# A change to a kernel

A Trainium2 kernel in raw Bass. Each change is traced through the code before it is run; then its result is given, and at the end why.

## The inputs

From the reference program:

~~~python
D_MODEL = 1024
BATCH = 1
SEQ = 128
DEPTH = 1
DEC_BATCH = 1
DEC_SEQ = 512
PAST_LEN = 256
GRID_W = 64
N_HEADS = 8
KV_HEADS = 2
Q_PER_KV = N_HEADS // KV_HEADS
HEAD_DIM = 64
ATTN_WIDTH = N_HEADS * HEAD_DIM
KV_WIDTH = KV_HEADS * HEAD_DIM
Q_BLOCK = 128
ROPE_THETA = 10000.0
ROPE_PAIRS = HEAD_DIM // 4
R_HEADS = 8
R_HEAD_DIM = 64
R_WIDTH = R_HEADS * R_HEAD_DIM
DECAY_RANK = 64
ICLR_RANK = 64
GATE_RANK = 128
R_IN_WIDTH = 3 * R_WIDTH + DECAY_RANK + ICLR_RANK + GATE_RANK
IN_WIDTH = ATTN_WIDTH + 2 * KV_WIDTH + R_IN_WIDTH + 2 * D_MODEL
D_FF = 2816
N_MOD = 6
NORM_EPS = 1e-6
GN_EPS = 64e-5
DECAY_OFFSET = 0.5
kernel_name = "hybrid_dit_attn_rwkv7_prefix_step"
~~~

The reference program's inputs, by name, type and shape:

~~~text
x_prompt: float32 [1, 128, 1024]
x_sample: float32 [1, 512, 1024]
cache_k: float32 [1, 1, 2, 256, 64]
cache_v: float32 [1, 1, 2, 256, 64]
state_rwkv: float32 [1, 1, 2, 8, 64, 64]
c: float32 [1, 1024]
c_ctx: float32 [1024]
w_ada: float32 [1, 1024, 6144]
b_ada: float32 [1, 6144]
norm1_g: float32 [1, 1024]
w_in: float32 [1, 1024, 4608]
q_norm_g: float32 [1, 64]
k_norm_g: float32 [1, 64]
rwkv_conv: float32 [1, 3, 1792]
rwkv_w0: float32 [1, 2, 512]
rwkv_w2: float32 [1, 2, 64, 512]
rwkv_a0: float32 [1, 2, 512]
rwkv_a2: float32 [1, 2, 64, 512]
rwkv_g2: float32 [1, 128, 512]
rwkv_k_k: float32 [1, 512]
rwkv_k_a: float32 [1, 512]
rwkv_r_k: float32 [1, 8, 64]
rwkv_ln_g: float32 [1, 512]
rwkv_ln_b: float32 [1, 512]
w_attn_br: float32 [1, 512, 1024]
w_rwkv_br: float32 [1, 512, 1024]
w_out: float32 [1, 1024, 1024]
norm2_g: float32 [1, 1024]
ffn_up: float32 [1, 1024, 5632]
ffn_conv: float32 [1, 3, 5632]
ffn_down: float32 [1, 2816, 1024]
final_norm_g: float32 [1024]
~~~

## The kernel

This version passes the check below. Parts that the changes do not touch are left out, as marked.

~~~python
from contextlib import ExitStack
import numpy as np
import concourse.bass as bass
from concourse import mybir
ALU = mybir.AluOpType
ACT = mybir.ActivationFunctionType
F32 = mybir.dt.float32
F32R = mybir.dt.float32r
I32 = mybir.dt.int32
AX = mybir.AxisListType.X
ds = bass.ds
P = 128
# ... lines 13 to 15 left out
LAT, CTX = 512, 128
# ... lines 17 to 29 left out
LEVELS = (2, 4, 8, 16)
CH = 64
QK = 2 * 2 * 768 + 2 * 4 * LAT
QA = QK + 2 * P + 7 * 2 * 192
NC = T // CH
NG = 5
# ... lines 36 to 40 left out
    at, n = {}, 0
# ... lines 42 to 44 left out
        at[name] = n
        n += w
    return at, n
def const_columns():
    at, n = {}, 0
    for name, w in (("ident", P), ("sel", 2), ("blk", P), ("rot", P), ("i64", CH), ("mar", 4 * CH), ("near", 2 * CH),
                    ("lev", len(LEVELS) * 2 * CH), ("last", 2 * CH), ("reset", T), ("cos", LAT), ("sin", LAT),
                    ("heads", 8)):
        at[name] = n
        n += w
    return at, n
def constants():
    at, n = const_columns()
# ... lines 58 to 73 left out
    put("i64", np.concatenate([np.eye(CH)] * 2))
    r, c = i[:, None] % CH, np.arange(CH)[None, :]
    put("mar", np.stack([np.stack([r < c, r <= c], 1), np.stack([r > c, r >= c], 1)], 1) * 1.0)
    put("near", np.stack([(r // 2 == c // 2) & (r < c), (r // 2 == c // 2) & (r > c)], 1) * 1.0)
    def half(a, m):
        return a % (2 * m) >= m
    lev = []
    for m in LEVELS:
        same = r // (2 * m) == c // (2 * m)
        lev.append(np.stack([same & half(r, m) & ~half(c, m), same & ~half(r, m) & half(c, m)], 1))
    put("lev", np.stack(lev, 1) * 1.0)
    put("last", np.stack([~half(r, 32) & half(c, 32), half(r, 32) & ~half(c, 32)], 1) * 1.0)
    put("reset", np.broadcast_to((np.arange(T) % CH != 0) * 1.0, (P, T)))
    f32 = np.float32
    row = np.repeat(np.arange(LAT // 64), 64).astype(f32)
# ... lines 89 to 94 left out
class Steps:
# ... lines 96 to 103 left out
    def last(self, ins):
        self.need(self.do(ins))
    def enter(self, i, per):
        self.before, self.per = self.n + 0, per
# ... lines 108 to 112 left out
def build(nc, io):
# ... lines 114 to 128 left out
    def sb(name, shape, dt=F32):
        n = 4 * int(np.prod(shape[1:]))
        t = nc.alloc_sbuf_tensor_at(name, shape, dt, offset=spot[0])
        spot[0] += (n + 31) // 32 * 32
        assert spot[0] <= top, (name, spot[0])
        return t
    def sem(name):
        return ctx.enter_context(nc.semaphore(name))
    ps = ctx.enter_context(nc.psum_tensor("ps", [P, 8, 512], F32))
    psf = ps[:, :, :].rearrange("p b n -> p (b n)")
    def bank(b, n=512, off=0):
        return psf[:, b * 512 + off:b * 512 + off + n]
# ... lines 141 to 158 left out
    whi, wlo = zip(*[[sb(f"{name}{s}", [P, WEL], F32R) for name in ("whi", "wlo")] for s in range(2)])
# ... lines 160 to 188 left out
    def attention_inputs(at, name):
# ... lines 190 to 192 left out
        k, q0, q1, kc, v = (qa[:, a:b] for a, b in zip(edges, edges[1:]))
# ... lines 194 to 211 left out
    pt = [sb(f"pt{s}", [P, 6, LAT]) for s in range(2)]
    cdiag = [pt[s][:, 4, :].rearrange("p (t n) -> p t n", t=4) for s in range(2)]
    rden = pt[1][:, 3, :]
    nmax = sb("nmax", [P, 40])
    den, lnd, nlse = (sb(name, [P, 32]) for name in ("den", "log_den", "neg_lse"))
    lse_hi = sb("lse_hi", [P, 32], F32R)
    lse_cols = sb("lse_columns", [P, 4, 64])
    early_tb = spot[0]
    spot[0] = raw_at
    q2f = [sb(f"q_and_lse{s}", [P, 4, LAT]) for s in range(2)]
    assert spot[0] == ring_at
    q2 = [q[:, :, :].bitcast(F32R) for q in q2f]
    aout = raw[0][:, :].rearrange("p (j n) -> p j n", j=4)
    assert early_tb + 24 * T <= qa_used_at
    spot[0] = h_end
    ar0 = sb("ar0", [P, 2, NC, 2, CH])
    ksum = [sb(f"ksum{s}", [P, T]) for s in range(2)]
    late_tb = spot[0]
    assert late_tb <= qa_at
    spot[0] = qa_at
    uc = [sb(f"uc{s}", [P, 3, T]) for s in range(2)]
    kt = [sb(f"kt{s}", [P, 2, T]) for s in range(2)]
    last_tb = spot[0]
    spot[0] += 4 * T
    bt = [sb(f"bt{s}", [P, 2, T]) for s in range(2)]
    ecs = [sb(f"ecs{s}", [P, 2, 3 * NC]) for s in range(2)]
    ex = [sb(f"ex{s}", [P, 2 * 3 * NC]) for s in range(2)]
    kfc = [sb(f"kfc{s}", [P, 2]) for s in range(2)]
    ar = [ar0, sb("ar1", [P, 2, NC, 2, CH])]
    hpw = [sb(f"hpw{s}", [P, 4 * P]) for s in range(2)]
# ... lines 242 to 247 stand in the diff
        out = []
        for j in range(9):
            if it:
                spot[0] = early_tb + 4 * T * j if j < 6 else last_tb if j == 8 else late_tb + (4 * ESIZE + 31) // 32 * 32 * (j - 6)
            elif j == 0:
                spot[0] = after_ring
            out.append(sb(f"tb{it}_{j}", [P, ESIZE if j in (6, 7) else T]))
            assert it or spot[0] <= norm_end
        return out
    tbs = [temporaries(it) for it in range(2)]
    spot[0] = ring_at
    akm, abm, bkt, rm = ([[], []] for _ in range(4))
    for g in (1, 0):
        for name, made in (("akm", akm), ("abm", abm), ("bkt", bkt)):
            for s in range(2):
                made[s].insert(0, sb(f"{name}{s}_{g}", [P, 2, 2, 2, CH]))
        if g:
            tm = [sb(f"tm{s}", [P, 2, 2, CH]) for s in range(2)]
# ... lines 266 to 277 stand in the diff
    spot[0] = ring_half
    ep = [[ysum[s][:, :, :].rearrange("p t n -> p (t n)")] + [sb(f"ep{s}_{j}", [P, T]) for j in range(1, 4)] for s in range(2)]
    spot[0] = qa_used_at
    bhi, blo = (sb(name, [P, 6, TP], F32R) for name in ("branch_hi", "branch_lo"))
    blo67 = [sb(f"branch_lo{k}", [P, TP], F32R) for k in (6, 7)]
    staged = [b[:, :].bitcast(F32) for b in blo67]
    gld_at = 8 * 18132
    assert spot[0] <= gld_at
    spot[0] = after_ring
    bhi67 = [sb(f"branch_hi{k}", [P, TP], F32R) for k in (6, 7)]
    bhi, blo = ([b[:, k, :] for k in range(6)] + [x[:, :] for x in more] for b, more in ((bhi, bhi67), (blo, blo67)))
    assert spot[0] <= after_ring + 2 * 2592
    spot[0] = gld_at
    gld = [sb(f"gld{s}", [P, 2, TP]) for s in range(2)]
    m1 = [sb(f"m1_{s}", [P, TP]) for s in range(2)]
    m2 = [sb(f"m2_{s}", [P, TP]) for s in range(2)]
    mhi = [sb(f"mhi{k}", [P, TP], F32R) for k in range(KD)]
    mlo = [sb(f"mlo{k}", [P, TP], F32R) for k in range(KD)]
    adl = [sb("adl0", [P, KD, 512])]
    adrow = [sb(f"adrow{s}", [P, 512]) for s in range(2)]
    assert spot[0] <= top, spot[0]
    spot[0] = norm_end
    x1 = sb("x1", [P, KD, TP])
    x1_end = spot[0]
    adl.append(sb("adl1", [P, KD, 512]))
    assert spot[0] <= gld_at
    spot[0] = x1_end
    h2hi = [sb(f"h2hi{k}", [P, TP], F32R) for k in range(KD)]
    h2lo = [sb(f"h2lo{k}", [P, TP], F32R) for k in range(KD)]
    af_at = spot[0]
# ... lines 308 to 329 left out
    i64 = cc("i64", CH)
    mar = cc("mar", 4 * CH).rearrange("p (d n) -> p d n", d=2)
    near = cc("near", 2 * CH).bitcast(I32).rearrange("p (d n) -> p d n", d=2)
    lev = cc("lev", len(LEVELS) * 2 * CH).bitcast(I32).rearrange("p (l d n) -> p l d n", l=len(LEVELS), d=2)
    last = cc("last", 2 * CH).bitcast(I32).rearrange("p (d n) -> p d n", d=2)
# ... lines 335 to 340 left out
        at = b * 512 + FLAT
# ... lines 342 to 346 left out
    def steps_of(ap, n=2):
        return ap.rearrange("p (d q n) -> p d q n", d=2, q=n)
# ... lines 349 to 377 left out
    rw_ld = [[sem(f"rwkv_loaded{it}_{s}") for s in range(2)] for it in range(2)]
# ... lines 379 to 381 left out
    pe_g = [sem(f"chunk_products{s}") for s in range(2)]
    dv_g = [sem(f"chunk_vector{s}") for s in range(2)]
    ac_g = [sem(f"chunk_scalar{s}") for s in range(2)]
    po_g = [sem(f"chunk_levels{s}") for s in range(2)]
# ... lines 386 to 409 left out
    LAGGED = ("P0", "U0", "S0", "Y0", "P1", "U1", "S1", "Y1")
    PE_ST = ["KB", "KA", "P0", "H1", "U0", "G1", "S0", "Y0", "H2", "G2", "P1", "H3", "U1", "G3", "S1", "Y1", "H4", "G4",
             "TR", "H5", "G5"]
    DV_ST = ["AB", "R0", "T0", "AK", "C1", "V1", "S0", "C2", "V2", "C3", "V3", "S1", "Y1", "C4", "V4", "V5"]
    AC_ST = ["P0", "H1", "U0", "H2", "P1", "H3", "U1", "Y1", "H4", "TR", "H5"]
    PO_ST = ["R0"]
    ADDED = (0, 3, 4)
    def in_order(names):
        for r in range(NG + 1):
            for name in names:
                g = r - (name in LAGGED)
                none = name == "S1" and g == NG - 1 or name == "Y1" and (
                    names is DV_ST and g not in ADDED or names is AC_ST and g in ADDED[1:])
                if 0 <= g < NG and not none:
# ... lines 424 to 427 left out
    for names in (PE_ST, DV_ST, AC_ST, PO_ST):
        COUNT[id(names)] = {stage: n + 1 for n, stage in enumerate(in_order(names))}
    def at_stage(names, it, g, name):
        count = COUNT[id(names)]
        return it * len(count) + count[g, name]
    def tile_of(g, d):
        return NT - 1 if g == 0 else g - 1 if d == 0 else NG - 1 - g
    def chunk_of(g, d, q):
        return 2 * tile_of(g, d) + (q if d == 0 else 1 - q)
# ... lines 437 to 439 left out
        at = 1024 * ((n + 1) % 3)
# ... lines 441 to 443 left out
    def columns_of(s, first, second, n=1):
        return ex[s][:, first:second + 1:second - first].unsqueeze(2).broadcast_to([P, 2, CH])
    @block.sync
    def _(sp):
# ... lines 448 to 470 left out
        for it in range(2):
            for s in range(2):
                sp.wait_ge(dv_g[s], at_stage(DV_ST, it, 0, "S1"))
# ... lines 474 to 526 left out
    def _(gp):
        phase_over(gp, 1)
        for kv in range(2):
            gp.dma_start(k2[:, kv, 512:768], ck_d[kv]).then_inc(cache_ld, 16)
        gp.dma_start(vo[:, 4:6, :, 64:128], cv_d.rearrange("p t (g n) -> p t g n", g=2)).then_inc(cache_ld, 16)
        for a in (0, 128):
            gp.memset(vo[:, :, :, a:a + 64].rearrange("p t g n -> p (t g) n"), 1.0).then_inc(ones_set, 1)
        for i in range(6):
            for s in range(2):
                gp.wait_ge(conv_done, 2 * i + s + 1)
                gp.dma_start(u_s[2 * i + s], uout[s][:, :]).then_inc(u_st[s], 16)
        gp.wait_ge(qst_done, 5)
        gp.dma_start(qa_s[:, 0:QK], qa_made[:, 0:QK]).then_inc(qa_st[0], 16)
        gp.dma_start(nk_d, qkv[:, 4, C0:C0 + CTX]).then_inc(kv_st, 16)
        gp.dma_start(nv_d, qkv[:, 5, C0:C0 + CTX]).then_inc(kv_st, 16)
        gp.dma_start(qc_s, qkv[:, 0:4, C0:C0 + CTX]).then_inc(qa_st[1], 16)
        gp.wait_ge(vt_copied, 1)
        gp.wait_ge(cache_ld, 48)
        gp.wait_ge(ones_set, 2)
        gp.dma_start(qa_s[:, QK:QA], qa_made[:, QK:QA]).then_inc(qa_st[1], 16)
        gp.wait_ge(kv_st, 32)
        gp.wait_ge(qa_st[0], 16)
        for s in range(2):
            gp.wait_ge(u_st[s], 16 * 6)
        gp.wait_ge(qa_st[1], 32)
        u_of = u_s.rearrange("(j h) p n -> h p j n", j=3)
        for s in range(2):
            gp.dma_start(hpw[s][:, :], hpw_d[s]).then_inc(rw_ld[0][s], 16)
            gp.dma_start(uc[s][:, :, :], u_of[s]).then_inc(rw_ld[0][s], 16)
        def presets(it, groups=range(NG)):
            for g, name, s in paired(PO_ST):
                if g not in groups:
                    continue
# ... lines 560 to 566 stand in the diff
                    gp.wait_ge(tile_done, 2 * BLK_BR)
                    presets(0, (0,))
                gp.wait_ge(tile_evac, 2 * i + s + 2 * (NBLK_U + NBLK_Q) + 3)
                gp.dma_start(gate_s[i, :, s, :], gout[s][:, :]).then_inc(g_st[s], 16)
        presets(0, range(1, NG))
        for s in range(2):
            gp.wait_ge(po_g[s], len(COUNT[id(PO_ST)]))
        for p in range(2):
            gp.memset(q2f[p][64:128], 0.0).then_inc(q2_zero, 1)
        gp.wait_ge(q2_zero, 2)
        for s in range(2):
            gp.wait_ge(g_st[s], 16 * NBLK_G)
        phase_over(gp, 2)
        phase_over(gp, 3)
        for s in range(2):
            gp.wait_ge(rw_st[s], 16)
            gp.dma_start(staged[s], br_s[s]).then_inc(b_ld[s], 16)
        for x in (bhi, blo):
            for k in range(4):
                for a, n in ((0, 1), (L0 + LAT, 1), (C0 + CTX, 2)):
                    gp.memset(x[k][:, a:a + n].bitcast(F32), 0.0).then_inc(pads_set, 1)
        gp.wait_ge(pads_set, 24)
        presets(1)
        gp.wait_ge(b_lo, 4)
        gp.wait_ge(pe_g[0], at_stage(PE_ST, 1, NG - 1, "Y1"))
        for f in range(KD):
            if f >= 2:
                gp.wait_ge(mf_done, f - 1)
            gp.dma_start(gld[f % 2][:, :, :], gate_s[f]).then_inc(gl_ld[f % 2], 16)
        gp.wait_ge(tile_done, 2 * BLK_OUT)
        gp.wait_ge(mf_done, KD)
# ... lines 598 to 600 left out
    def _(pe):
        def dense_tile(s, j, ks, xh, xl, outs, width, stop=True):
            for n, k in enumerate(ks):
                hi = whi[s][:, k * width + j * P:k * width + j * P + P]
                lo = wlo[s][:, k * width + j * P:k * width + j * P + P]
                first, last = n == 0, n == len(ks) - 1
                for w, x in ((hi, xl[n]), (lo, xh[n]), (hi, xh[n])):
                    for o, v in zip(outs, halves(x)):
                        mm = pe.matmul(o, w, v, start=first, stop=last and w is hi and x is xh[n])
                    first = False
# ... lines 611 to 620 left out
        def dense_first(b, rows, xh, xl):
            pe.wait_ge(lo_done, b + 1)
            pe.wait_ge(hi_done, b + 1)
            for k in range(KD):
                pe.wait_ge(h_done, rows + k + 1)
                for j in range(2):
                    hi = whi[b % 2][:, k * 256 + j * P:k * 256 + j * P + P]
                    lo = wlo[b % 2][:, k * 256 + j * P:k * 256 + j * P + P]
                    for q, (w, x) in enumerate(((hi, xl[k]), (lo, xh[k]), (hi, xh[k]))):
                        for o, v in zip(out_halves(2 * j), halves(x)):
# ... lines 631 to 642 left out
        def square_sum(x, outs, first, last):
            for o, v in zip(outs, halves(x)):
                mm = pe.matmul(o, onesr[:, :].bitcast(F32), v, start=first, stop=last)
# ... lines 646 to 682 left out
        def turn_v():
            pe.wait_ge(arot_used, 5)
            for t in range(NT):
                src = qkv[:, 5, (L0 + t * P if t < 4 else C0):(L0 + t * P if t < 4 else C0) + P]
                mm = pe.transpose(bank(7 - t // 4, P, P * (t % 4)), src, ident)
# ... lines 688 to 695 left out
        def chunk_stage(it, g, name, s):
            b0, b1, b2, b3 = range(4 * s, 4 * s + 4)
            half = [slice(64 * h, 64 * h + 64) for h in range(2)]
            q = int(name[1]) if name in LAGGED else None
            def dv(n, gg=g):
                pe.wait_ge(dv_g[s], at_stage(DV_ST, it, gg, n))
            def ac(n, gg=g):
                pe.wait_ge(ac_g[s], at_stage(AC_ST, it, gg, n))
            def tokens(d, q):
                c = chunk_of(g, d, q)
                return slice(CH * c, CH * c + CH)
            def state(n):
                return smid[s] if g == 0 else si[s][(2 * g - 2 + n) % 2]
            first = g == 0 and q == 0
            if name in ("KB", "KA"):
                if g == 0:
                    pe.wait_ge(dv_prep, 10 * it + 10)
                elif name == "KA":
                    dv("V5", g - 1)
                else:
                    ac("H5", g - 1)
                b, src = (b1, bt[s]) if name == "KB" else (b0, kt[s])
                for d in range(2):
                    for q in range(2):
                        for r in half:
                            mm = pe.matmul(bank(b, P, P * (2 * d + q))[r], src[r, d, tokens(d, q)],
                                           ar[s][r, d, chunk_of(g, d, q), :, :].rearrange("p a n -> p (a n)"),
                                           start=True, stop=True)
            elif name == "TR":
                if g > 0:
                    dv("S1", g - 1)
                else:
                    ac_turned(it, s)
                for d in range(2):
                    for q in range(2):
                        for n, src in enumerate((bt[s], kt[s])):
                            for r in half:
                                mm = pe.matmul(bank(b2, CH, CH * (4 * d + 2 * q + n))[r], src[r, d, tokens(d, q)], ident[r, r],
# ... lines 734 to 780 stand in the diff
                    out = bank(b2, CH, 2 * P + CH * d)
                    if not first:
                        for r in half:
                            pe.matmul(out[r], ident[r, r], state(q)[r, d, :], start=True, stop=False)
                    for r in half:
                        pe.matmul(out[r], bkt[s][g % 2][r, d, q, 1, :], vt64[s][r, chunk_of(g, d, q), :], start=first, stop=False)
                    for r in half:
# ... lines 788 to 798 stand in the diff
                    for r in half:
                        pe.matmul(out[r], vt64[s][r, c, :], akm[s][g % 2][r, d, q, 1, :], start=True, stop=False)
                    for r in half:
                        mm = pe.matmul(out[r], uw[s][r, d, :], abm[s][g % 2][r, d, q, 1, :], start=False, stop=first)
                    if not first:
                        for r in half:
                            mm = pe.matmul(out[r], state(q)[r, d, :], ar[s][r, d, c, 1, :], start=False, stop=True)
            mm.then_inc(pe_g[s], 1)
        def ac_turned(it, s):
            pe.wait_ge(vt_turned[s], it + 1)
        def turn_values(it, s):
            for c in range(NC):
                for h in range(2):
                    r = slice(64 * h, 64 * h + 64)
                    mm = pe.matmul(bank(4 * s + 2 if it else 4 + 2 * s, CH, CH * c)[r], uc[s][r, 2, CH * c:CH * c + CH], ident[r, r], start=True,
                                   stop=True)
            mm.then_inc(pe_vt[s], 1)
        def chunks(it):
            for s in range(2):
                if it:
                    turn_values(it, s)
                else:
                    pe.wait_ge(vt_turned[s], 1)
            for g, name, s in paired(PE_ST):
                if it == 0 and g == 0 and s == 0 and name in ("KB", "TR"):
                    pe.wait_ge(tile_evac, 2 * BLK_BR + (1 if name == "KB" else 2))
                chunk_stage(it, g, name, s)
            for j in range(4):
                for s in range(2):
                    if j == 0:
                        pe.wait_ge(dv_g[s], at_stage(DV_ST, it, NG - 1, "Y1"))
# ... lines 830 to 849 left out
        def prepare_product(it, n):
# ... lines 851 to 855 left out
            else:
# ... lines 857 to 860 left out
                rows = slice(64 * low, 64 * low + 64)
# ... lines 862 to 889 left out
        def row_scores(n):
# ... lines 891 to 894 left out
            for keys in (slice(0, 512), slice(512, 768)):
# ... lines 896 to 899 left out
        def lse_turn(half, b):
            pe.wait_ge(lse_done, half + 1)
# ... lines 902 to 904 left out
        def context_rows():
            for j in range(4):
                for p in range(2):
                    rows = slice(64 * p, 64 * p + 64)
# ... lines 909 to 923 left out
        def context_scores():
            for p in range(2):
                pe.wait_ge(diag_done, 1 + p)
                pe.matmul(bank(6 + p), onesr[:, :].bitcast(F32), cdiag[p].rearrange("p t n -> p (t n)"), start=True, stop=False)
                rows = slice(64 * p, 64 * p + 64)
# ... lines 929 to 1006 left out
        def out_first():
# ... lines 1008 to 1010 left out
            for k in range(KD):
# ... lines 1012 to 1016 left out
                for q, (w, x) in enumerate(((hi, mlo[k]), (lo, mhi[k]), (hi, mhi[k]))):
                    for o, v in zip(out_halves(0), halves(x)):
# ... lines 1019 to 1049 left out
        def down_unit(n, s, k, again=False):
# ... lines 1051 to 1054 left out
            for f in (2, 3, 0, 1) if k == 0 and not again else range(4):
# ... lines 1056 to 1062 left out
                for q, (w, x) in enumerate(((hi, xl), (lo, xh), (hi, xh))):
                    for o, v in zip(outs, halves(x, TP - 2)):
# ... lines 1065 to 1082 left out
    def _(ac):
# ... lines 1084 to 1090 left out
        def x_rsqrt():
            ac.wait_ge(sq_used, KD)
            st.last(ac.activation(rs[:, :], tile(4), ACT.Ln, scale=1.0 / D, bias=EPS))
# ... lines 1094 to 1104 left out
        def modulate(n, scale, shift_at, hi):
            for k in range(KD):
# ... lines 1107 to 1114 left out
                ac.activation(hi[k][:, :], hf[k % 2][:, :], ACT.Copy).then_inc(hh_done, 1)
        def split_hi(b, s):
            ac.activation(whi[s][:, :], raw[s][:, :], ACT.Copy).then_inc(hi_done, 1)
# ... lines 1118 to 1124 left out
        def mod_row(n):
            ac.wait_ge(ada_done, n + 1)
            ac.activation(modrow[:, n * 512:n * 512 + 512], bank(2 + n % 2), ACT.Copy).then_inc(row_done, 1)
# ... lines 1128 to 1141 left out
        def conv_evac(n, j, wcol, fr, fa, conv_k):
# ... lines 1143 to 1145 left out
            ac.activation(fr[j][:, :], tile(2 * j), ACT.Copy)
# ... lines 1147 to 1151 left out
        def q_rsqrt(i):
# ... lines 1153 to 1155 left out
            st.last(ac.activation(arn[i % 2][:, :], psf[:, 2048:2048 + TP], ACT.Ln, scale=1.0 / 64, bias=EPS))
            ac.activation(arn[i % 2][:, :], arn[i % 2][:, :], ACT.Exp, scale=-0.5).then_inc(arn_done, 1)
        def v_turned():
            ac.wait_ge(vt_done, 1)
            for t in range(NT):
                dst = vo[:, t if t < 4 else 6, :, 64:128]
                ins = ac.activation(dst, bank(7 - t // 4, P, P * (t % 4)).rearrange("p (g n) -> p g n", g=2), ACT.Copy)
            ins.then_inc(vt_copied, 1)
        for k in range(6):
# ... lines 1165 to 1168 left out
            ac.activation(qkv[:, k, :], tile(2 * (k % 2)), ACT.Copy).then_inc(tile_evac, 1)
# ... lines 1170 to 1200 left out
        def prep_tanh(it, e, j):
# ... lines 1202 to 1206 left out
            dst, bias = ((tbs[it][3], hw0), (tbs[it][4], ha0))[j]
            ac.activation(dst[:, :], product_of(it, 2 + 2 * e + j), ACT.Tanh, scale=0.5,
# ... lines 1209 to 1223 left out
        def values_turned(it):
            for s in range(2):
                ac.wait_ge(pe_vt[s], it + 1)
                at = 4 * s + 2 if it else 4 + 2 * s
                ac.activation(vt64[s][:, :, :].rearrange("p t n -> p (t n)"), bank(at, T), ACT.Copy).then_inc(vt_turned[s], 1)
# ... lines 1229 to 1250 left out
                        prep_tanh(0, t // 2 - 2, n)
                    key_factor(0, t // 2 - 2)
                elif 4 <= t < 12:
                    prep_decays(0, t // 2 - 2)
                elif t == 14:
                    ac.wait_ge(dv_prep, 10)
                    values_turned(0)
        def attention_hi(k):
            ac.activation(bhi[k][:, L0:L0 + LAT], aout[:, k, :], ACT.Copy)
            ac.activation(bhi[k][:, C0:C0 + CTX], qc[:, k, :], ACT.Copy).then_inc(b_hi, 1)
        def rwkv_hi(k, of):
            ac.activation(bhi[k], of, ACT.Copy).then_inc(b_hi, 1)
        def between_stages(g, name):
            if name in ("H2", "H4") and 1 <= g <= 3:
                k = 2 * g - 2 + (name == "H4")
                if k < 4:
                    attention_hi(k)
                else:
                    ac.wait_ge(b_ld[k - 4], 16)
                    rwkv_hi(k, staged[k - 4])
            if g == NG - 1 and name in ("U0", "U1"):
                q = int(name[1])
                if q == 0:
                    ac.wait_ge(w_ld[0], 8 * BLK_BR + 16)
                cols = slice(4 * P * 2 * q, 4 * P * 2 * q + 4 * P * 2)
                ac.activation(whi[0][:, cols], raw[0][:, cols], ACT.Copy).then_inc((half_hi, hi_done)[q], 1)
        def chunks(it):
            if it:
                values_turned(1)
            for g, name, s in paired(AC_ST):
# ... lines 1281 to 1290 stand in the diff
                    ins = ac.activation(ysum[s][:, NT - 1, :], bank(b3, P, P * place_of(g, 0)), ACT.Copy)
                else:
                    t0, t1 = sorted((tile_of(g, 0), tile_of(g, 1)))
                    ins = ac.activation(ysum[s][:, t0:t1 + 1:t1 - t0, :], bank(b3, 2 * P).rearrange("p (d n) -> p d n", d=2), ACT.Copy)
                ins.then_inc(ac_g[s], 1)
                if it and s:
                    between_stages(g, name)
            for s in range(2):
                ac.wait_ge(dv_e[s], 3 * it + 1)
                ac.activation(ep[s][2][:, :], ep[s][1][:, :], ACT.Square).then_inc(ac_e[s], 1)
            ac.activation(scrap[:, :], onesr[:, 0:1].bitcast(F32), ACT.Ln)
            for s in range(2):
                at = (4 * s + 2) * 512
                ac.wait_ge(pe_e[s], 4 * it + 2)
                ac.activation(ep[s][2][:, :], psf[:, at:at + T], ACT.Ln, scale=1.0 / 64, bias=GN_EPS).then_inc(ln_done, 1)
            for s in range(2):
                ac.wait_ge(ln_done, 2 * it + s + 1)
                ac.activation(ep[s][2][:, :], ep[s][2][:, :], ACT.Exp, scale=-0.5).then_inc(ac_e[s], 1)
            for s in range(2):
                ac.wait_ge(rwo_done, 2 * it + s + 1)
                if it:
                    rwkv_hi(6 + s, rwo[s][:, :])
        chunks(0)
        phase_over(ac, 2)
        def between_heads(i):
            if i == 1:
                key_squares(1)
            elif 2 <= i < 4:
                key_norm_log(1, i - 2)
            elif i == 4:
# ... lines 1321 to 1334 left out
        def denominator_logs(half):
            ac.wait_ge(rexp_done, 16 * half + 16)
            ac.activation(lnd[:, 16 * half:16 * half + 16], den[:, 16 * half:16 * half + 16], ACT.Ln).then_inc(lnd_done, 1)
# ... lines 1338 to 1371 left out
        def ada_row(n):
            ac.wait_ge(ada_done, n + 1)
            ac.wait_ge(modt_done, n - 2)
            ac.activation(adrow[n % 2][:, :], bank(4), ACT.Copy).then_inc(row_done, 1)
        ac.wait_ge(w_ld[1], 8 * BLK_BR + 16)
        split_hi(BLK_BR + 1, 1)
        for f in range(KD):
# ... lines 1379 to 1383 left out
            ac.activation(mhi[f][:, :], m1[f % 2][:, :], ACT.Copy).then_inc(m_hi, 1)
# ... lines 1385 to 1394 left out
        st.last(ac.activation(rs[:, :], tile(6), ACT.Ln, scale=1.0 / D, bias=EPS))
# ... lines 1396 to 1398 left out
        def up_block(b, j0, s, first, split):
            for j in range(2):
                conv_evac(2 * b + j, j, pc("fconv", 6 * j0 + 3 * j + 1), fraw, facc, None if first else 2 * j0 + NU + j - 1)
# ... lines 1402 to 1410 left out
        def down_hi(n, s, k, first):
            ac.wait_ge(wd_ld[s], 8 * (n - s) + 16)
            if not first:
                ac.wait_ge(d_used, n - 1)
            second = first and s == 1
            ac.activation(whi[0][:, 512:1024] if second else whi[s][:, 0:512], raw[s][:, 0:512], ACT.Copy)
            ac.activation((dhi_second if second else dhi[s])[:, :], af[:, k, :], ACT.Copy).then_inc(d_hi, 1)
# ... lines 1418 to 1437 left out
        st.last(ac.activation(yrs[:, :], tile(0), ACT.Ln, scale=1.0 / D, bias=EPS))
        ac.activation(yrs[:, :], yrs[:, :], ACT.Exp, scale=-0.5).then_inc(rs_done, 1)
    @block.vector
    def _(dv):
# ... lines 1442 to 1449 left out
        def scaled(n, k, src):
            TT(xr[n][k % len(xr[n])][:, :], src[:, k, :], rs[:, :], ALU.mult).then_inc(xr_done, 1)
        def modulate(n, src, hi, lo, made):
            ahead = len(xr[n])
            for k in range(made, ahead):
                scaled(n, k, src)
            for k in range(KD):
                dv.wait_ge(hh_done, n * KD + k + 1)
                TT(lo[k][:, :], hf[k % 2][:, :], hi[k][:, :].bitcast(F32), ALU.subtract).then_inc(h_done, 1)
                if k + ahead < KD:
                    scaled(n, k + ahead, src)
# ... lines 1461 to 1471 left out
        st.last(STT(sc, sc, 1.0, cin, ALU.add, ALU.mult))
# ... lines 1473 to 1484 left out
        def mod_columns(at, n, b, off=0):
            return TT(modT[:, at:at + n, :], bank(b, 2 * n, off).rearrange("p (k c) -> p k c", c=2),
                      pc("bada", at, n).unsqueeze(2).broadcast_to([P, n, 2]), ALU.add)
        def one_plus(dst, at, g):
            return STT(dst[:, :, :], modT[:, at:at + KD, :], 1.0, pc(g, 0, KD).unsqueeze(2).broadcast_to([P, KD, 2]),
                       ALU.add, ALU.mult)
        dv.wait_ge(modt_done, ADA_EARLY - 1)
        st.last(mod_columns(0, 16, 6))
# ... lines 1493 to 1497 left out
        def convolve(n, j, taps, fr, fa, outs):
            dv.wait_ge(tile_evac, n + 3)
            st.last(STT(fa[j][:, 1:TP - 1], fr[j][:, 0:TP - 2], taps(0), fa[j][:, 1:TP - 1], ALU.mult, ALU.add))
# ... lines 1501 to 1503 left out
        def u_tile(n, t, dst, wait_stored):
# ... lines 1505 to 1507 left out
            convolve(n, j, lambda q: pc("rconv", 3 * t + q), craw, cacc,
                     ((L0, LAT, dst[:, 0:LAT]), (C0, CTX, dst[:, LAT:T])))
# ... lines 1510 to 1520 left out
        def roped(i):
# ... lines 1522 to 1526 left out
            if j < 4:
                TT(row, rt1[:, :], rt2[:, :], ALU.add).then_inc(aq_done, 1)
                dv.wait_ge(aq_done, i)
                for h in range(2):
                    half = qkv[64 * h:64 * h + 64, j, L0:L0 + LAT]
                    ins = dv.tensor_copy(qst[h][0:64, j, :], half)
                st.last(ins)
                for h in range(2):
                    half = qkv[64 * h:64 * h + 64, j, L0:L0 + LAT]
                    ins = TT(qst[h][64:128, j, :], half, qst[h][0:64, j, :].bitcast(F32), ALU.subtract)
                ins.then_inc(qst_done, 1)
            else:
                for kv in range(2):
                    rows = slice(64 * kv, 64 * kv + 64)
                    ins = TT(k2[:, kv, 0:LAT], rt1[rows, :], rt2[rows, :], ALU.add)
                dv.wait_ge(cache_ld, 48)
                st.last(ins)
                for h in range(2):
                    ins = dv.tensor_copy(kst[64 * h:64 * h + 64, 0], k2[:, :, :])
                st.last(ins)
# ... lines 1547 to 1562 left out
        def prepare(it):
# ... lines 1564 to 1566 left out
            for s in range(2):
# ... lines 1568 to 1575 left out
                for d in range(2):
                    dv.wait_ge(prep_read, 10 * it + 4 * s + 5 + 2 * d)
                    st.last(TS(lw[:, :], lw[:, :], -EHALF, -EHALF, ALU.mult, ALU.add))
                    st.last(dv.tensor_tensor_scan(ci[:, :], reset, lw[:, :], 0.0, ALU.mult, ALU.add))
                    yield
                    mid, end = by_chunk(ci[:, :])[:, :, CH // 2 - 1], by_chunk(ci[:, :])[:, :, CH - 1]
                    e = ecs[s][:, d, :]
                    dv.tensor_copy(e[:, 0:NC], mid)
                    TS(cim[:, :, 0], mid, -1.0, None, ALU.mult)
                    st.last(TT(e[:, NC:2 * NC], end, mid, ALU.subtract))
                    TT(e[:, 2 * NC:3 * NC - 1], e[:, NC:2 * NC - 1], e[:, 1:NC], ALU.add)
                    TT(cim[:, :, 1:CH + 1], by_chunk(ci[:, :]), mid.unsqueeze(2).broadcast_to([P, NC, CH]), ALU.subtract)\
                        .then_inc(dv_prep, 1)
                    kd = ksum[s] if d == 0 else tb[0]
                    dv.wait_ge(kf_done, 4 * it + 2 * s + d + 1)
                    m_kd = st.do(TT(kd[:, :], tb[0][:, :], uk, ALU.mult))
                    yield
                    if d == 0:
                        dv.wait_ge(dv_prep, 10 * it + 5 * s + 1)
                    dv.wait_ge(prep_read, 10 * it + 4 * s + 6 + 2 * d)
                    STT(tb[1][:, :], rate[:, :], 1.0, kk[:, :], ALU.add, ALU.mult).then_inc(b_made, 1)
                    st.need(m_kd)
                    if d == 1:
                        TT(ksum[s][:, :], ksum[s][:, :], kd[:, :], ALU.add)
                    yield
                    dv.wait_ge(ac_prep, 8 * it + 2 * s + 5 + d)
                    before, at = slice(0, CH), slice(1, CH + 1)
                    ea, er, eb = (up[:, :, before], up[:, :, at], cim[:, :, at]) if d == 0 else \
                        (cim[:, :, at], cim[:, :, before], up[:, :, before])
                    STT(ar[s][:, d, :, 0, :], by_chunk(kk[:, :]), -1.0, ea, ALU.mult, ALU.mult)
                    TT(ar[s][:, d, :, 1, :], by_chunk(uc[s][:, 0, :]), er, ALU.mult)
                    yield
                    dv.wait_ge(b_made, 4 * it + 2 * s + d + 1)
                    TT(by_chunk(kt[s][:, d, :]), by_chunk(kd[:, :]), eb, ALU.mult)
                    STT(by_chunk(bt[s][:, d, :]), by_chunk(tb[1][:, :]), 0.5, eb, ALU.mult, ALU.mult).then_inc(dv_prep, 1)
                    yield
        def chunk_stage(it, g, name, s):
# ... lines 1613 to 1618 stand in the diff
                dv.wait_ge(pe_g[s], at_stage(PE_ST, it, g, n))
            if name in ("AB", "AK"):
                b, dst = (b1, abm[s]) if name == "AB" else (b0, akm[s])
                product("KB" if name == "AB" else "KA")
                ins = TT(dst[g % 2][:, :, :, :, :].rearrange("p d q a n -> p d q (a n)"), steps_of(bank(b)),
# ... lines 1624 to 1641 stand in the diff
                n = 2 * g - 2 + q
                if g == 0:
                    dst, f = (smid[s], (28, 58)) if q == 0 else (stf[s], (19, 38))
                else:
                    dst, f = si[s][(n + 1) % 2], (20 + n, 56 - n)
                if g == 0 and q == 0 and it == 1:
                    dv.wait_ge(ns_st[s], 16)
                ins = TT(dst[:, :, :], bank(b2, P, 2 * P).rearrange("p (d n) -> p d n", d=2), columns_of(s, *f), ALU.mult)
            else:
                product("Y1")
                if g == 0:
                    dv.wait_ge(ac_g[s], at_stage(AC_ST, it, 0, "Y1"))
                    t = ysum[s][:, NT - 1, :]
                    ins = TT(t, bank(b3, P, P * place_of(g, 1)), t, ALU.add)
                else:
                    t0, t1 = sorted((tile_of(g, 0), tile_of(g, 1)))
                    t = ysum[s][:, t0:t1 + 1:t1 - t0, :]
                    ins = TT(t, bank(b3, 2 * P).rearrange("p (d n) -> p d n", d=2), t, ALU.add)
            ins.then_inc(dv_g[s], 1)
        def first_states(it):
            for s in range(2):
                dv.wait_ge(ex_done[s], 2 * it + 2)
                ins = TT(si[s][0][:, :, :], stv[s], columns_of(s, 0, 47), ALU.mult)
            ins.then_inc(sl_done, 1)
        def lows(k):
            dv.wait_ge(b_hi, k + 1)
            if k < 4:
                for at, of in ((slice(L0, L0 + LAT), aout[:, k, :]), (slice(C0, C0 + CTX), qc[:, k, :])):
                    ins = TT(blo[k][:, at], of, bhi[k][:, at].bitcast(F32), ALU.subtract)
            else:
                ins = TT(blo[k], staged[k - 4] if k < 6 else rwo[k - 6][:, :], bhi[k].bitcast(F32), ALU.subtract)
            ins.then_inc(b_lo, 1)
        def first_weights_lo(q):
# ... lines 1675 to 1678 left out
            cols = slice(4 * P * 2 * q, 4 * P * 2 * q + 4 * P * 2)
# ... lines 1680 to 1682 left out
        def between_stages(g, name):
            if name in ("V2", "V4") and 1 <= g <= 3:
                lows(2 * g - 2 + (name == "V4"))
            if g == NG - 1 and name == "S0":
                first_weights_lo(0)
        def epilogue(it):
# ... lines 1689 to 1702 left out
            for s in range(2):
# ... lines 1704 to 1706 left out
                st.last(STT(y, y, pc("lng", 2 * it + s), ep[s][2][:, :], ALU.mult, ALU.mult))
                dv.wait_ge(dv_e[s], 3 * it + 3)
                st.last(STT(y, e3, pc("lnb", 2 * it + s), y, ALU.add, ALU.add))
# ... lines 1710 to 1723 left out
        first = prepare(0)
        for t in range(2 * NBLK_G):
# ... lines 1726 to 1731 left out
            if 4 <= t < 12:
                for part in range((3 if t % 4 == 2 else 4) if t % 2 == 0 else 2):
                    next(first)
# ... lines 1735 to 1741 left out
        def lse_columns(half):
            at = slice(16 * half, 16 * half + 16)
            dv.wait_ge(lnd_done, half + 1)
            dv.wait_ge(max_done, 16 * half + 16)
            st.last(TT(nlse[:, at], nmax[:, at], lnd[:, at], ALU.subtract))
            st.last(dv.tensor_copy(lse_hi[:, at], nlse[:, at]))
            if half:
                dv.wait_ge(lse_turned, 1)
            by_tile = [x.rearrange("p (h t) -> p t h", t=4) for x in (lse_hi[:, at].bitcast(F32), nlse[:, at])]
            dv.tensor_copy(lse_cols[:, :, 4 * half:4 * half + 4], by_tile[0])
            TT(lse_cols[:, :, 8 + 4 * half:12 + 4 * half], by_tile[1], by_tile[0], ALU.subtract).then_inc(lse_done, 1)
# ... lines 1753 to 1770 left out
        def context_diagonals():
# ... lines 1772 to 1775 left out
            st.last(ins)
            for p in range(2):
                TT(cdiag[p], ident.unsqueeze(1).broadcast_to([P, 4, P]),
                   nmax[:, 32 + 4 * p:36 + 4 * p].unsqueeze(2).broadcast_to([P, 4, P]), ALU.mult).then_inc(diag_done, 1)
# ... lines 1780 to 1832 left out
        st.last(mod_columns(16, 8, 6))
        st.last(TS(g1h[:, :, :], modT[:, 16:16 + KD, :], 0.5, None, ALU.mult))
        for o in range(KD):
# ... lines 1836 to 1845 left out
            if o == 6:
                dv.wait_ge(modt_done, 9)
                st.last(mod_columns(24, 16, 5, 16))
# ... lines 1849 to 1854 left out
        st.last(mod_columns(40, 8, 5, 48))
        TS(g2h[:, :, :], modT[:, 40:40 + KD, :], 0.5, None, ALU.mult)
        next_lo(BLK_UP + 1, 1)
        def up_block(b, j0, s, split):
            for j, dst in ((0, fcu), (1, fcg)):
                convolve(2 * b + j, j, lambda q, j=j: pc("fconv", 6 * j0 + 3 * j + q), fraw, facc, ((1, TP - 2, dst[:, :]),))
# ... lines 1861 to 1863 left out
            st.last(STT(fcg[:, :], ftg[:, :], 1.0, fcg[:, :], ALU.add, ALU.mult))
# ... lines 1865 to 1915 left out
def lay_out(i):
# ... lines 1917 to 1937 left out
    state = i["state_rwkv"][0, l].reshape(2, 4, 2, 64, 64).transpose(1, 2, 4, 0, 3).reshape(4, P, P)
    return {
# ... lines 1940 to 1943 left out
        "hpw": np.ascontiguousarray(np.concatenate([wlow, g2w, state], 2)),
# ... lines 1945 to 1950 left out
def kernel(**inputs):
# ... lines 1952 to 1957 left out
    y, nk, nv, ns = (r.results[0][f"out_{k}"] for k, _ in OUTS)
    y = y.transpose(2, 0, 1).reshape(TP, D)
    heads = lambda a: a.reshape(2, 64, CTX).transpose(0, 2, 1)[None, None]
    state = ns.reshape(4, 2, 64, 2, 64).transpose(3, 0, 1, 4, 2).reshape(1, 1, 2, 8, 64, 64)
    return (np.ascontiguousarray(y[None, C0:C0 + CTX]), np.ascontiguousarray(y[None, L0:L0 + LAT]),
            np.ascontiguousarray(heads(nk)), np.ascontiguousarray(heads(nv)), np.ascontiguousarray(state))
~~~

## The check

Each version is built for the chip and then run in the instruction-level simulator with its race detector on. The run must end, and the outputs must be finite and agree with the reference within bounds. A version can fail by a data race, a semaphore race, a deadlock, NaN or inf, wrong values, a read of memory that it has not written, or a refusal by the build. The simulator fills memory that was never written with NaN and refuses most reads of bytes that still belong to an earlier tile.

## Change 1, to the kernel above

~~~diff
--- before.py
+++ after.py
@@ -242,6 +242,7 @@
     wcur = [w[:, 0:2 * P].rearrange("p (d n) -> p d n", d=2) for w in hpw]
     gcur = [w[:, 2 * P:3 * P] for w in hpw]
     stv = [w[:, 3 * P:4 * P].rearrange("p (d n) -> p d n", d=2) for w in hpw]
+    smid = [sb(f"smid{s}", [P, 2, CH]) for s in range(2)]
     assert spot[0] <= keep_u, (spot[0], keep_u)
     ESIZE = NC * (CH + 1)
     def temporaries(it):
@@ -266,12 +267,11 @@
             hm = [sb(f"hm{s}", [P, 2, 2, CH]) for s in range(2)]
             assert spot[0] == ring_half
     for s in range(2):
-        rm[s] += [sb(f"rm{s}_{g}", [P, 2, 2, CH]) for g in range(2)]
+        rm[s] += [sb(f"rm{s}_{g}", [P, 3, 2, CH]) for g in range(2)]
     vt64 = [sb(f"vt64_{s}", [P, NC, CH]) for s in range(2)]
     pw = [sb(f"pw{s}", [P, 2, CH]) for s in range(2)]
     uw = [sb(f"uw{s}", [P, 2, CH]) for s in range(2)]
     si = [[sb(f"si{s}_{n}", [P, 2, CH]) for n in range(2)] for s in range(2)]
-    smid = [sb(f"smid{s}", [P, 2, CH]) for s in range(2)]
     ysum = [sb(f"ysum{s}", [P, NT, P]) for s in range(2)]
     rwo = [sb(f"rwo{s}", [P, TP]) for s in range(2)]
     assert spot[0] <= qa_used_at, (spot[0], qa_used_at)
@@ -560,7 +560,7 @@
                 if g >= 2:
                     gp.wait_ge(pe_g[s], at_stage(PE_ST, it, g - 2, "U1"))
                 gp.tensor_copy(rm[s][g % 2][:, :, :, :].rearrange("p d q n -> p (d q) n"),
-                               i64.unsqueeze(1).broadcast_to([P, 4, CH])).then_inc(po_g[s], 1)
+                               i64.unsqueeze(1).broadcast_to([P, 6, CH])).then_inc(po_g[s], 1)
         for i in range(NBLK_G):
             for s in range(2):
                 if i == NBLK_G - 1 and s == 1:
@@ -734,47 +734,56 @@
                                                start=True, stop=True)
             elif name[0] == "H":
                 l = int(name[1])
-                dv("T0" if l == 1 else f"C{l - 1}")
-                for d in range(2):
-                    for q in range(2):
-                        for r in half:
-                            mm = pe.matmul(bank(b1, CH, CH * (2 * d + q))[r], abm[s][g % 2][r, d, q, 0, :], tm[s][r, d, q, :],
-                                           start=True, stop=True)
+                dv("AK" if l == 1 else f"C{l - 1}")
+                for q in range(2):
+                    for d in range(2):
+                        for r, away in zip(half, half[::-1]):
+                            mm = pe.matmul(bank(b0 + d, CH, CH * q)[away if d else r], abm[s][g % 2][r, d, q, 0, :],
+                                           tm[s][r, d, q, :], start=True, stop=True)
             elif name[0] == "G":
                 l = int(name[1])
                 ac(f"H{l}")
-                dv("AK" if l == 1 else f"V{l - 1}")
-                for d in range(2):
-                    for q in range(2):
-                        for r in half:
-                            left, right = rm[s][g % 2][r, d, q, :], hm[s][r, d, q, :]
+                if l > 1:
+                    dv(f"V{l - 1}")
+                for q in range(2):
+                    for d in range(2):
+                        for r, away in zip(half, half[::-1]):
+                            at = away if d else r
+                            turned, right = rm[s][g % 2][at, 2 * d, q, :], hm[s][at, d, q, :]
                             if l == 5:
-                                left, right = right, left
-                            mm = pe.matmul(bank(b0, CH, CH * (2 * d + q))[r], left, right, start=True, stop=True)
+                                mm = pe.matmul(bank(b0, CH, 4 * CH + CH * (2 * d + q))[at], right, turned, start=True, stop=True)
+                            else:
+                                mm = pe.matmul(bank(b0 + d, CH, 2 * CH + CH * q)[r], turned, right, start=True, stop=True)
             elif name[0] == "P":
                 if q == 0:
                     ac("TR")
+                    if g > 0:
+                        if g - 1 in ADDED:
+                            dv("Y1", g - 1)
+                        else:
+                            ac("Y1", g - 1)
                     if g == 1:
                         pe.wait_ge(sl_done, it + 1)
                     elif g > 1:
                         dv("S1", g - 1)
                 else:
                     dv("S0")
-                for d in range(2):
-                    for r in half:
-                        mm = pe.matmul(bank(b2, CH, CH * d)[r], akm[s][g % 2][r, d, q, 0, :], vt64[s][r, chunk_of(g, d, q), :],
-                                       start=True, stop=first)
-                    if not first:
-                        for r in half:
-                            mm = pe.matmul(bank(b2, CH, CH * d)[r], ar[s][r, d, chunk_of(g, d, q), 0, :], state(q)[r, d, :],
-                                           start=False, stop=True)
+                for n in range(1 if first else 2):
+                    for d in range(2):
+                        for r, away in zip(half, half[::-1]):
+                            left, right = (ar[s][r, d, chunk_of(g, d, q), 0, :], state(q)[r, d, :]) if n else \
+                                (akm[s][g % 2][r, d, q, 0, :], vt64[s][r, chunk_of(g, d, q), :])
+                            mm = pe.matmul(bank(b2 + d, CH, 6 * CH)[away if d else r], left, right, start=n == 0,
+                                           stop=first or n == 1)
             elif name[0] == "U":
                 ac(f"P{q}")
                 if q == 0:
                     dv("V5")
                 for d in range(2):
-                    for r in half:
-                        mm = pe.matmul(bank(b2, CH, P + CH * d)[r], rm[s][g % 2][r, d, q, :], pw[s][r, d, :], start=True, stop=True)
+                    for r, away in zip(half, half[::-1]):
+                        at = away if d else r
+                        mm = pe.matmul(bank(b2 + d, CH, 7 * CH)[r], rm[s][g % 2][at, 2 * d, q, :], pw[s][at, d, :], start=True,
+                                       stop=True)
             elif name[0] == "S":
                 ac(f"U{q}")
                 for d in range(2):
@@ -788,11 +797,6 @@
                         mm = pe.matmul(out[r], bkt[s][g % 2][r, d, q, 0, :], uw[s][r, d, :], start=False, stop=True)
             else:
                 ac(f"U{q}")
-                if q == 0 and g > 0:
-                    if g - 1 in ADDED:
-                        dv("Y1", g - 1)
-                    else:
-                        ac("Y1", g - 1)
                 for d in range(2):
                     c = chunk_of(g, d, q)
                     out = bank(b3, CH, P * place_of(g, d) + CH * (c % 2))
@@ -1281,10 +1285,10 @@
                 b0, b1, b2, b3 = range(4 * s, 4 * s + 4)
                 ac.wait_ge(pe_g[s], at_stage(PE_ST, it, g, name))
                 if name[0] == "H":
-                    ins = ac.activation(hm[s][:, :, :, :].rearrange("p d q n -> p (d q n)"), bank(b1, 4 * CH), ACT.Copy)
+                    ins = ac.activation(hm[s][:, :, :, :].rearrange("p d q n -> p d (q n)"), ps[:, b0:b0 + 2, 0:2 * CH], ACT.Copy)
                 elif name[0] in "PU":
-                    dst, at = (pw[s], 0) if name[0] == "P" else (uw[s], P)
-                    ins = ac.activation(dst[:, :, :].rearrange("p d n -> p (d n)"), bank(b2, P, at), ACT.Copy)
+                    dst, at = (pw[s], 6 * CH) if name[0] == "P" else (uw[s], 7 * CH)
+                    ins = ac.activation(dst[:, :, :], ps[:, b2:b2 + 2, at:at + CH], ACT.Copy)
                 elif name == "TR":
                     ins = ac.activation(bkt[s][g % 2][:, :, :, :, :].rearrange("p d q b n -> p (d q b n)"), bank(b2), ACT.Copy)
                 elif g == 0:
@@ -1613,6 +1617,7 @@
             b0, b1, b2, b3 = range(4 * s, 4 * s + 4)
             each = [P, 2, 2, CH]
             r1, t1 = rm[s][g % 2], tm[s]
+            half = [slice(64 * h, 64 * h + 64) for h in range(2)]
             def mine(n):
                 dv.wait_ge(dv_g[s], at_stage(DV_ST, it, g, n))
             def product(n):
@@ -1624,18 +1629,27 @@
                          mar.unsqueeze(2).broadcast_to([P, 2, 2, P]), ALU.mult)
             elif name == "R0":
                 dv.wait_ge(po_g[s], at_stage(PO_ST, it, g, "R0"))
-                ins = dv.copy_predicated(r1[:, :, :, :], near.unsqueeze(2).broadcast_to(each), steps_of(bank(b1))[:, :, :, 0:CH])
+                made = steps_of(bank(b1))[:, :, :, 0:CH]
+                ins = dv.copy_predicated(r1[:, 0:2, :, :], near.unsqueeze(2).broadcast_to(each), made)
+                for r, away in zip(half, half[::-1]):
+                    ins = dv.copy_predicated(r1[away, 2, :, :], near[r, 1].unsqueeze(1).broadcast_to([CH, 2, CH]), made[r, 1])
             elif name == "V5":
                 product("G5")
-                ins = dv.copy_predicated(r1[:, :, :, :], last.unsqueeze(2).broadcast_to(each), steps_of(bank(b0, 4 * CH)))
+                ins = dv.copy_predicated(r1[:, 0:3:2, :, :], last.unsqueeze(2).broadcast_to(each), steps_of(bank(b0, 4 * CH, 4 * CH)))
             elif name[0] == "C":
                 l = int(name[1])
                 product(f"G{l}")
-                ins = dv.copy_predicated(t1[:, :, :, :], lev[:, l - 1].unsqueeze(2).broadcast_to(each), steps_of(bank(b0, 4 * CH)))
+                ins = dv.copy_predicated(t1[:, :, :, :], lev[:, l - 1].unsqueeze(2).broadcast_to(each),
+                                         ps[:, b0:b0 + 2, 2 * CH:4 * CH].rearrange("p d (q n) -> p d q n", q=2))
             elif name == "T0" or name[0] == "V":
                 mine("R0" if name == "T0" else "C" + name[1])
-                src, dst = (r1, t1) if name == "T0" else (t1, r1)
-                ins = dv.transpose(dst[:, :, :, :].rearrange("p d q n -> p (d q n)"), src[:, :, :, :].rearrange("p d q n -> p (d q n)"))
+                if name == "T0":
+                    ins = dv.transpose(t1[:, :, :, :].rearrange("p d q n -> p (d q n)"),
+                                       r1[:, 0:2, :, :].rearrange("p d q n -> p (d q n)"))
+                else:
+                    for r, away in zip(half, half[::-1]):
+                        dv.transpose(r1[away, 2, :, :].rearrange("p q n -> p (q n)"), t1[r, 1, :, :].rearrange("p q n -> p (q n)"))
+                    ins = dv.transpose(r1[:, 0, :, :].rearrange("p q n -> p (q n)"), t1[:, 0, :, :].rearrange("p q n -> p (q n)"))
             elif name[0] == "S":
                 q = int(name[1])
                 product(name)
~~~

### Trace

1. The hunks, in order.
- `smid` moves from the ring area to just after `hpw`, under the `keep_u` assertion.
- `rm` grows from `[P,2,2,CH]` to `[P,3,2,CH]`; everything after it shifts.
- The Pool preset covers 6 blocks instead of 4.
- PE `H` and `G` use banks b0+d, with the partition halves crossed for d=1; `H1` waits `AK`, and `G1` drops that wait.
- `P` and `U` use b2+d at columns 384 and 448. The wait on `Y1` of g-1 moves from `Y0` to `P0`.
- ACT evacuates two banks at once for `H`, `P` and `U`.
- DVE `R0`, `V5`, `C` and `V` follow the new layout, and `R0` and `V` write crossed halves.

2. Crossed data. For d=1, `H` reads head r and writes `away`, so `hm[:,1]` is swapped. `R0` and `V` fill `r1[away,2]` from head r, so index 2 is swapped too. `G` takes both operands at `at=away` and writes `[r]`, so `C` merges unswapped data into `t1`. `G5` writes `[at]`, which is swapped, and `V5` merges it into `r1[:,0:3:2]`. The mask `last` depends on `r % CH` only, so the swap does not alter it. `P` writes `pw[:,1]` swapped; `U` reads index 2 and `pw` at `at` and writes `[r]`, so `uw` is plain again for `S` and `Y`. Index 1 of `rm` is read only by `T0`, after `R0` fills it. The values agree.

3. Addresses. `H` writes columns 0..127 of b0 and b1, and ACT reads `0:2*CH`. `G1` to `G4` write 128..255, and `C` reads `2*CH:4*CH`. `G5` writes b0 at 256..511, and `V5` reads `bank(b0, 4*CH, 4*CH)`. `P` and `U` evacuations read 384..447 and 448..511 of b2 and b3. All match.

4. Banks b0 and b1. Can `H1` meet DVE reads of the KB and KA products? DVE order is AB, R0, T0, AK, and `H1` waits `AK`, so all three readers are done. `G_l` waits `ac(H_l)`, and `H_{l+1}` waits `C_l`. KA of the next g waits `V5`, and KB waits ACT `H5`. `G1` inherits the `AK` order from `H1` on the same queue. Closed.

5. Bank b3 is new for `P` and `U`. Before `P0(g)`, Y1(g-1) must have left b3. The moved wait picks DVE for g-1 in (0,3) and ACT for 1 and 2; `in_order` creates DVE Y1 for 0,3,4 and ACT Y1 for 0,1,2, so the counts exist. DVE's Y1(0) itself waits for ACT's. Both Y1 evacuations stand in round g, and `P0(g)` in round g+1, so no cycle forms. `U0` waits ACT `P0`, `Y0` waits ACT `U0`, and `Y1` waits ACT `U1`.

6. Written bits. `P` opens groups in b2 and b3, each quadrant pair once (n=0), then adds with n=1. No start comes between for the same bank and quadrants. `Y0` is finished when `P1` clears the b3 bits, and `Y1` starts its own columns. `place_of` is left out, but the g>0 evacuation `bank(b3, 2*P)` shows columns 0..255; for g=0 the columns cannot be read from the printed lines.

7. Row tiles. The Trainium skill's PSUM page says two TensorE writes from different row tiles of one tiling mode into one bank and quadrant collide. Within `H`, b0 maps row tile r to quadrants r, and b1 maps r to away, one row tile per quadrant; `G` keeps that mapping, and b3 in `P` and `U` is crossed consistently. `Y0` in b3 is uncrossed and `P1` crossed. In rounds with `H2` and `G2` between them, `ac(H2)` proves `Y0` complete. In the last round (g=4) those are absent, and `P1` waits only `dv("S0")`, whose product precedes `Y0`. `P1` first issues its b2 matmuls on the same tiles (0,0) and (64,64) that `Y0` used, then the crossed ones, so the overlap is narrow, though no semaphore covers it. This remains a small residue.

8. DVE operands. `R0` gives `copy_predicated` an SBUF mask at r, PSUM data at r and an SBUF output at `away`. It has one SBUF input, so the rule on two SBUF inputs in different quadrants is not touched unless the destination counts as an input. Shapes are [64,2,64] on all three. Output at other partitions than the input already occurs in `dv.tensor_copy(qst[h][0:64, j, :], half)`. The transposes are 32×32 blocks, [64,128] each; levels up to 16 stay inside such a block.

9. Overwrites in `rm`. `V_l` follows `C_l`, hence `G_l`; `G_{l+1}` waits `V_l`. The unnumbered transposes precede the counting one on a strict FIFO. The preset for g waits `U1` of g-2, the last reader. Closed.

10. Space. `ring_half` is 16384 bytes past `ring_at`; g=0 products take 12288 more. The `rm` tiles now take 4×1536=6144 instead of 4096, ending at ring_half+18432. `q2f` implies WEL=2048, so `after_ring` is ring_half+16384, and `rm1_0` at 15360..16896 crosses it by 512 bytes, into `tb0_0`. The net growth is 1024 bytes here and 1024 under `keep_u`; both limits are left out.

11. Does `presets(0, (0,))` meet live `tb0_0`? Its last reader is the final `kt` product of `prepare(0)`. That generator has 11 yields per s, 22 in all, and t=4..11 consumes 4+2+3+2+4+2+3+2=22, so DVE finishes at t=11. The preset waits `tile_done` 2·BLK_BR, the end of the last gate tile (t=15), four tiles later. PE needs `lo_done` from DVE for the last gate block; whether that split stands before or after the last two parts is left out. The later preset `range(1, NG)` follows the last `tile_evac`, past ACT's wait on `dv_prep` 10 if ACT makes it. No printed line breaks the order.

12. Other aliases. `ep` ends at ring_half+15360, covering `rm0_*`, whose readers precede the final Y1 on PE. `bhi67` now covers `rm1` tails and `vt64`, written only after the last chunk. `smid` is alive only in g=0 together with `uc` and `hpw`. Closed.

13. Weighing. The data flow and waits agree throughout. The riskiest new access is the crossed write of b3 by `P0`, closed by the moved `Y1` wait. What remains open is the spill over `tb0_0`, the last-round `Y0`/`P1` adjacency, and the hidden space limits. A pass is the likelier forecast, with a data race next.

Verdict before the run: it passes the check (chance of passing: 64 in 100).

### Result

The version failed with a data race.

~~~text
PsumBankConflict: PSUM bank conflict (core 0): PE WRITE(ps) and the earlier PE WRITE(ps) both use PSUM bank 3, partitions 64-95, and nothing orders them: the earlier instruction is PE instruction #3590 and engine PE is only synchronized with PE instructions through #3566. PSUM collision: two Tensor Engine matmuls from different row tiles (stationary operands at SBUF partitions 64 and 0, tiling mode 64x64) write the same PSUM bank quadrant (partitions 64-127 and 64-127) without ordering. The PE array runs different row tiles of one tiling mode concurrently; on trn2 this is NRT error 1004 (PSUM_COLLISION) at 4 or more fp32 columns per matmul and silently wrong sums at 1-2 columns.
Prior Instruction I-4664 :  PE Matmult out=[dt.float32@ps_set+263744:[[4096, 64], [1, 64]]] in=[dt.float32@ar0_133_set+165312:[[2560, 64], [1, 64]], dt.float32@si0_0_197_set+8256:[[128, 64], [1, 64]]] start_tensor_calc=False stop_tensor_calc=True tile_size=(64, 64) tile_position=(64, 64)  update:S[chunk_products0]++1
Current Instruction I-4681 :  PE Matmult out=[dt.float32@ps_set+264064:[[4096, 64], [1, 64]]] in=[dt.float32@vt64_0_191_set:[[640, 64], [1, 64]], dt.float32@akm0_0_181_set+384:[[512, 64], [1, 64]]] start_tensor_calc=True stop_tensor_calc=False tile_size=(64, 64) tile_position=(0, 64) 
~~~

## Trying a fix

Step 7 found this. I-4664 reads `ar0` and `si0_0` and writes column 64 of bank 3: `Y0`, g=4, d=1, tile (64,64). I-4681 writes column 384: crossed `P1`, tile (0,64). The repair has `P1` wait for that `Y0` on `pe_g[s]`.

~~~diff
--- before.py
+++ after.py
@@ -769,4 +769,5 @@
                 else:
                     dv("S0")
+                    pe.wait_ge(pe_g[s], at_stage(PE_ST, it, g, "Y0"))
                 for n in range(1 if first else 2):
                     for d in range(2):
~~~

The increment sits on the last matmul of `Y0`, issued before `P1` for the same s, so the wait is met without a cycle and orders all of `Y0` before the crossed writes, for both s and both passes. Other changes of row tile in b1 and b3 already pass through a DVE or ACT wait. No count or space total changes. Left open are the spill over `tb0_0` and the second pass, which the first fault may have hidden. Chance of passing: 80 in 100.

The patched version passed the check.

The run confirms that the conflict is gone and that no second fault appears in the simulator; the patched version was not run on a chip. The wait cures the fault. For g below 4 it repeats order that `H2` and `G2` already give. In the last group the wait also holds back the b2 matmuls of `P1`, although only those into b3 need the order. That the other changes of row tile in b1 and b3 pass through a wait can be read only for the printed chunk stages; most of the products after the last stage are left out.

## Why change 1 failed

The rule is in the message and in the Trainium skill's PSUM page: matmuls from different row tiles of one tiling mode may not write one bank and quadrant unordered, and different columns do not help. Before the change `P1` wrote b2 uncrossed, and of the chunk stages only `Y` wrote b3, also uncrossed.

A chip is exposed too: that page measured error 1004 for such writes. Whether the two overlap in time here is not run.

The trace in hindsight. Step 7 found the very pair and the last-round gap, then let it go: "so the overlap is narrow, though no semaphore covers it". It assumed that two `P1` matmuls in bank b2 on the tiles `Y0` had used would all but separate the pair. Issue on one queue is not completion, and different row tiles run concurrently, so nothing printed orders them. The collision rule cited in that same step asks for ordering, whatever the width of the window. Step 13 then called it an "adjacency" beside a forecast of a pass, and its "The data flow and waits agree throughout" is false for this pair.

Step 6 says "`Y0` is finished when `P1` clears the b3 bits", which contradicts step 7 for g=4. Step 5 went through b3 before `P0` and then the ACT waits of `U0`, `Y0` and `Y1`, but left out `P1`. The missing wait that step 7 found there was not counted as a fault.

Two descriptions are too broad, without bearing on the fault. Step 1 gives banks b0+d and crossed halves for all of `G`, but `G5` writes b0 alone, each half from its own rows. Step 8 calls the transposes "[64,128] each"; that holds for the two crossed ones in `V`, while the third covers [128,128] and `T0` covers [128,256].

To carry over. When a change makes matmuls from different row tiles of one tiling mode write one PSUM bank and quadrant, check that a completion wait, direct or through another engine, or an explicit drain orders each such pair, also in the last round, where stages that supplied the ordering can fall away.
